# A change to a kernel

A Trainium2 kernel in raw Bass. Each change is traced through the code before it is run; then its result is given, and at the end why.

## The inputs

From the reference program:

~~~python
D_MODEL = 1024
BATCH = 1
SEQ = 256
DEPTH = 2
D_FF = 4 * D_MODEL
NORM_EPS = 1e-6
N_EVEN = (DEPTH + 1) // 2
N_ODD = DEPTH // 2
GDN_HEADS = 8
GDN_HEAD_DIM = 64
GDN_WIDTH = GDN_HEADS * GDN_HEAD_DIM
GDN_CONV = 4
GDN_CHUNK = 64
SC_WIDTH = D_MODEL - GDN_WIDTH
SC_CONV = 3
EVEN_IN = 4 * GDN_WIDTH + 2 * GDN_HEADS + 3 * SC_WIDTH
NSA_HEADS = 16
NSA_HEAD_DIM = D_MODEL // NSA_HEADS
NSA_KV_GROUPS = 4
NSA_HPG = NSA_HEADS // NSA_KV_GROUPS
NSA_KV_WIDTH = NSA_KV_GROUPS * NSA_HEAD_DIM
CMP_BLOCK = 32
CMP_STRIDE = 16
CMP_HIDDEN = 256
SEL_BLOCK = 64
N_SELECT = 16
WINDOW = 512
Q_BLOCK = 128
ODD_IN = NSA_HEADS * NSA_HEAD_DIM + 6 * NSA_KV_WIDTH + 3 * NSA_HEADS
ROPE_THETA = 500000.0
ROPE_DIM = NSA_HEAD_DIM // 4
N_A = DEPTH // 2
N_B = DEPTH - N_A
D_FF_2 = ((8 * D_MODEL // 3 + 127) // 128) * 128
FFN_RES_SCALE = 0.5
D_A = 2 * D_MODEL
CHUNK = 128
SGU_GROUPS = 8
SGU_GROUP_DIM = D_A // SGU_GROUPS
SB_HEADS = 16
SB_HEAD_DIM = D_MODEL // SB_HEADS
SB_KV_HEADS = 4
def setup_inputs(seed=0):
    out = dict(first_inputs(seed))
    for name, value in second_inputs(seed + 1).items():
        if name != "x":
            out[name + "_2"] = value
    return out
def setup_inputs(seed=0):
    import zlib
    import numpy as np
    out = dict(_drawn_inputs(seed))
    spreads = {}
    factors = {'mix_norm': 3.625,
     'mlp_norm': 12.65,
     'final_norm': 4.569,
     'ev_o_norm': 41.98,
     'od_cmp_pos': 17.961,
     'ffn_norm_2': 3.967,
     'mix_norm_2': 4.007,
     'a_ln_g_2': 35.484,
     'a_ln_b_2': 34.894,
     'a_b_s_2': 4.92,
     'kv_norm_2': 21.305,
     'final_norm_2': 8.404}
    for name, (base, spread) in spreads.items():
        noise = np.random.default_rng([zlib.crc32(name.encode()), seed]).standard_normal(out[name].shape)
        drawn = base * np.exp(spread * noise) if base else spread * noise
        out[name] = jnp.asarray(drawn.astype(out[name].dtype))
    for name, factor in factors.items():
        out[name] = (out[name] * factor).astype(out[name].dtype)
    return out
~~~

## The kernel

This version passes the check below. Parts that the changes do not touch are left out, as marked.

~~~python
from contextlib import ExitStack
import concourse.bass as bass
from concourse import mybir
F32 = mybir.dt.float32
F32R = mybir.dt.float32r
ACT = mybir.ActivationFunctionType
ALU = mybir.AluOpType
AXX = mybir.AxisListType.X
P = 128
T = 256
TT = T // P
D = 1024
DK = D // P
NB = 512
PK = 4
PANEL = PK * NB
RING = 4
# ... lines 18 to 21 left out
KB = 1024
# ... lines 23 to 40 left out
        self.name, self.kt, self.blocks = name, kt, blocks
        self.per = -(-kt // PK)
        self.panel, self.block = panel, block
def lay_out_products(layers):
    owner = {"ev": "mix0", "od": "mix1"}
    out, panel, block = {}, 0, 0
    for name, kt, blocks in PRODUCTS:
        head = name.split("_")[0]
        if owner.get(head, head) not in layers:
# ... lines 50 to 54 left out
def const_table():
    import numpy as np
    c, cols = {}, []
    def put(name, a):
        a = np.asarray(a, np.float32).reshape(P, -1)
        start = sum(x.shape[1] for x in cols)
        c[name] = (start, start + a.shape[1])
        cols.append(a)
# ... lines 63 to 73 left out
        half = 1 << (level - 1)
# ... lines 75 to 80 left out
    put("cmp_add", np.where(seen, 0, -BIG))
    put("cmp_mul", seen)
    inv = np.float32(500000.0) ** (-np.arange(0, 16, 2, dtype=np.float32) / np.float32(16))
    ang = tok.astype(np.float32) * inv.astype(np.float32)[None, None, :]
    put("cos", np.cos(ang, dtype=np.float32))
# ... lines 86 to 93 stand in the diff
CONST_WIDTH = max(b for _, b in CONST_AT.values())
CONST_FIRST = CONST_AT["neg_half"][1]
def build(nc, dram, layers=LAYERS):
    prod, panels = lay_out_products(layers)
    at, t, x, r = {}, 0, 0, 0
    hidden_batches = {"mlp": FF // NB, "ffn": FF2 // 256}
    for layer in layers:
        at[layer] = (t, x, r)
# ... lines 102 to 104 left out
        elif layer in ("fin1", "fin2"):
            x, r = x + 2, r + 1
        elif kind in hidden_batches:
# ... lines 108 to 111 left out
    for layer in layers:
        hidden_before[layer] = count
        count += hidden_batches.get(layer[:3], 0)
    following = dict(zip(layers, layers[1:]))
    def early_norm(layer):
        nxt = following.get(layer)
        return nxt if layer[:3] != "fin" and nxt in NORMS else None
# ... lines 119 to 121 left out
    with ExitStack() as ctx:
        def sb(name, shape, dt=F32):
            return ctx.enter_context(nc.sbuf_tensor(name, shape, dt))
        def sem(name):
            return ctx.enter_context(nc.semaphore(name))
# ... lines 127 to 132 left out
        raw = sb("raw", [P, RING, PANEL])
        w_hi = sb("w_hi", [P, 2, PANEL], F32R)
        w_lo = sb("w_lo", [P, 2, PANEL], F32R)
        x_sb = sb("x_sb", [P, TT, D])
        h_hi = sb("h_hi", [P, DK, T], F32R)
        h_lo = sb("h_lo", [P, DK, T], F32R)
# ... lines 139 to 147 left out
        def view(name, shape, at_byte, dt=F32):
            return nc.alloc_sbuf_tensor_at(name, shape, dt, offset=arena_at + at_byte)
# ... lines 150 to 225 left out
        ns_cst = view("ns_cst", [P, 4, TT * 16], 51 * KB)
        ns_kcv = view("ns_kcv", [P, TT, 8, 2, 64], 60 * KB)
        kv_tm = view("kv_tm", [P, TT, NB], 92 * KB)
# ... lines 229 to 235 stand in the diff
        tps = ps[:, 4:6, :].rearrange("p b n -> p (b n)").rearrange("p (f t) -> p f t", t=T)
        def cst(name):
            a, b = CONST_AT[name]
            return const[:, a:b]
        ident = cst("ident")
        two = {b: ps[:, b:b + 2, :] for b in range(0, 8, 2)}
        raw_full = [sem(f"raw_full{i}") for i in range(RING)]
        hi_ready = sem("hi_ready")
        lo_ready = sem("lo_ready")
        w_used = sem("w_used")
# ... lines 246 to 263 left out
        y_hi = sem("y_hi")
        y_lo = sem("y_lo")
# ... lines 266 to 364 left out
        ns_w = sem("ns_w")
        ns_tp = sem("ns_tp")
        ns_ts = sem("ns_ts")
# ... lines 368 to 386 stand in the diff
            if layer[:3] in hidden_batches:
                h0 = hidden_before[layer]
                read[layer + "_up"] = (act_tm, 2 * h0, 2) if layer[:3] == "mlp" else (tm_ready, h0, 1)
# ... lines 390 to 402 left out
        block = ctx.enter_context(nc.Block())
        mixers = [a for a in layers if a in ("mix0", "mix1", "sb")]
        normed = [a for a in layers if a in NORMS]
        def y_before(layer):
            return TT * mixers.index(layer)
# ... lines 408 to 420 stand in the diff
                if wait_lo is not None:
                    sp.wait_ge(lo_ready, wait_lo)
                sp.dma_start(raw[:, slot, :], dram["stream"][panel, :, :]).then_inc(raw_full[slot], 16)
            sp.dma_start(const[:, 0:CONST_FIRST], dram["const"][:, 0:CONST_FIRST]).then_inc(params_loaded, 16)
            sp.dma_start(norm_t[:, :, :], dram["norm_t"]).then_inc(params_loaded, 16)
            sp.dma_start(x_sb[:, :, 0:NB], dram["x"][:, :, 0:NB]).then_inc(x_loaded, 16)
            load(0, 0, None)
            sp.dma_start(x_sb[:, :, NB:], dram["x"][:, :, NB:]).then_inc(x2_loaded, 16)
# ... lines 429 to 441 left out
            if "fin2" in layers:
                n = at["fin2"][1]
                for half in range(2):
                    cols = slice(half * NB, (half + 1) * NB)
                    sp.wait_ge(x_ready, n + half + 1)
                    sp.dma_start(dram["out"][:, :, cols], x_sb[:, :, cols]).then_inc(out_stored, 16)
# ... lines 448 to 454 left out
        def _(pe):
            def multiply(q, b, bs, i, j, a_hi, a_lo, k_at=0, halves=(0, 1)):
# ... lines 457 to 544 left out
            def in_product(layer, q, between={}):
                enter(layer, q)
                for b in range(1, q.blocks):
                    for j in range(q.per):
                        multiply(q, b, b, 0, j, h_hi, h_lo)
                        if b + 0.5 * j in between:
                            between[b + 0.5 * j]()
            def out_product(layer, q):
                for b in range(q.blocks):
                    for j in range(q.per):
                        if b == 1 and j == 1 and early_norm(layer):
                            norm_batch(early_norm(layer), 0)
                        if b == 0:
                            pe.wait_ge(y_lo, y_banks(layer, TT) - (1 if j == 0 and layer != "mix0" else 0))
                        multiply(q, b, b, 0, j, h_hi, h_lo)
# ... lines 560 to 568 left out
            def spatial_gating():
                q, out = prod["sgu_in"], prod["sgu_out"]
                t0 = at["sgu"][0] + 2
                def mix(pair):
                    if pair:
                        pe.wait_ge(sgu_s, TT * pair)
                    for tt in range(TT):
                        for g in range(2):
                            at_col = (2 * pair + g) * 256
# ... lines 578 to 603 left out
            def stick_breaking():
                q, out = prod["sb_q"], prod["sb_out"]
                def keys_t():
                    pe.wait_ge(sb_copied, 2)
                    pe.wait_ge(t_lo, at["sb"][0] + 2)
                    for n in range(2):
                        for f in range(2):
                            for tt in range(TT):
# ... lines 612 to 674 stand in the diff
                    pe.wait_ge(gd_in, TT * (n + 1))
                    if n == 0:
# ... lines 677 to 683 left out
                def gate_rows():
                    pe.wait_ge(gd_split, 2)
                    for tt in range(TT):
                        rows = slice(tt * P, (tt + 1) * P)
                        for k in range(DK):
                            hi, lo = gd_wab_hi[:, k * 16:(k + 1) * 16], gd_wab_lo[:, k * 16:(k + 1) * 16]
                            dst = ps[:, 6, tt * 16:(tt + 1) * 16]
# ... lines 691 to 694 left out
                def gate_sums():
                    pe.wait_ge(gd_gg, 1)
                    g = gd_g[:, 5, :, :].rearrange("p t h -> p (t h)")
                    for n, name in enumerate(("cum", "chunk", "even", "odd")):
                        done = pe.matmul(ps[:, 7, n * 16:(n + 1) * 16], cst(name), g, start=(n == 0), stop=True,
                                         skip_group_check=True)
# ... lines 701 to 833 left out
                def query_t(n, bank, done_sem):
                    for f in range(2):
                        for tt in range(TT):
                            at_col = NS_COL["q"] + (2 * n + f) * P
                            done = pe.transpose(ps[:, bank, f * T + tt * P:f * T + (tt + 1) * P],
                                                ns_tm[:, tt, at_col:at_col + P], ident)
                    done.then_inc(done_sem, 1)
# ... lines 841 to 986 left out
        def _(act):
            def split(q, b, bs, i, j):
                static = q.panel + q.per * bs + j
                panel = q.panel + q.per * b + j
                half = min(PK, q.kt - PK * j) // 2 * NB
                act.wait_ge(raw_full[static % RING], 16 * (static // RING + 1) + 16 * i)
                if static >= 2:
                    act.wait_ge(w_used, panel - 1)
                for s in range(2):
                    part = slice(s * half, (s + 1) * half)
                    act.activation(w_hi[:, static % 2, part], raw[:, static % RING, part],
                                   ACT.Copy).then_inc(hi_ready, 1)
            def norm_store(layer, half):
# ... lines 1000 to 1016 left out
                                   accum_out=ss[:, tt:tt + 1]).then_inc(ss_ready, 1)
            def enter(layer, q):
# ... lines 1019 to 1025 stand in the diff
                if at[layer][1]:
                    split(q, 0, 0, 0, 1)
                norm_store(layer, 1)
                if not at[layer][1]:
                    split(q, 0, 0, 0, 1)
# ... lines 1031 to 1036 left out
            def hidden_layer(layer, f_count):
                up, down = prod[layer + "_up"], prod[layer + "_down"]
                t0 = at[layer][0] + 2
                def evacuate(b, bs):
                    act.wait_ge(w_used, up.panel + up.per * (b + 1))
                    bank = acc[(up.block + bs) % 2]
                    for tt in range(TT):
                        if f_count == 4:
                            done = act.activation(tm[:, tt, :], bank[tt], ACT.Relu, scale=rstd[:, tt:tt + 1])
                        else:
                            done = act.activation(tm[:, tt, 0:256], bank[tt][:, 0:256], ACT.Silu,
                                                  scale=rstd[:, tt:tt + 1])
                        done.then_inc(act_tm, 1)
                def store_t(b):
                    act.wait_ge(tps_ready, t0 + b + 1)
                    act.activation(hid_hi2[:, bass.ds(b * (f_count * T), f_count * T)],
                                   tps[:, 0:f_count, :].rearrange("p f t -> p (f t)"), ACT.Copy).then_inc(t_hi, 1)
# ... lines 1054 to 1093 left out
            def copy_block(q, dst, done_sem, func=ACT.Copy):
                def evacuate(b):
                    act.wait_ge(w_used, q.panel + q.per * (b + 1))
                    for tt in range(TT):
                        act.activation(dst(tt, b), acc[(q.block + b) % 2][tt], func,
                                       scale=rstd[:, tt:tt + 1]).then_inc(done_sem, 1)
                return evacuate
            def out_product(layer, q):
                for b in range(q.blocks):
                    for j in range(q.per):
                        if b or j >= 2:
                            split(q, b, b, 0, j)
                next_norm(layer, q.panel + q.per + 1)
# ... lines 1107 to 1110 left out
            def store_y(layer, tt, tiles=8, bank=4):
                n = y_before(layer) + tt
                if layer == "mix0":
                    act.wait_ge(y_tps, n + 1)
                for k in range(tiles // 4):
                    act.activation(h_hi[:, 4 * k:4 * k + 4, tt * P:(tt + 1) * P],
                                   ps[:, bank + k, :].rearrange("p (f t) -> p f t", t=P), ACT.Copy).then_inc(y_hi, 1)
            def spatial_gating():
# ... lines 1119 to 1121 left out
                def evacuate(b):
                    act.wait_ge(w_used, q.panel + q.per * (b + 1))
                    for tt in range(TT):
                        sums = {"accum_out": v_sums[:, tt, b:b + 1]} if b < 4 else {}
                        act.activation(sgu_z[:, tt, b * NB:(b + 1) * NB], acc[(q.block + b) % 2][tt],
                                       ACT.Gelu_apprx_tanh, scale=rstd[:, tt:tt + 1], **sums).then_inc(sgu_in, 1)
# ... lines 1128 to 1142 left out
                for b in range(out.blocks):
                    for j in range(out.per):
                        if b == 0:
                            act.wait_ge(tps_ready, t0 + j + 1)
                            act.activation(hid_hi2[:, 4 * j * T:4 * (j + 1) * T], tps.rearrange("p f t -> p (f t)"),
                                           ACT.Copy).then_inc(t_hi, 1)
                            if j + 1 < out.per:
                                split(out, b, b, 0, j + 1)
                        else:
                            if j == 3 and early_norm("sgu"):
                                norm_store(early_norm("sgu"), 0)
# ... lines 1154 to 1201 stand in the diff
                    act.wait_ge(w_used, q.panel + q.per * (b + 1))
                    if 0 < b < 6:
                        act.wait_ge(gd_tp, b)
                    for tt in range(TT):
                        dst, func = (tm[:, tt, :], ACT.Copy) if b < 6 else (gd_z[:, tt, :], ACT.Silu)
                        act.activation(dst, acc[(q.block + b) % 2][tt], func, scale=rstd[:, tt:tt + 1]).then_inc(gd_in, 1)
                def store(n):
                    if n == 4:
                        return
                    dst = (gd_x[:, 0:4, 3:], gd_x[:, 4:8, 3:], gd_x[:, 8:12, 3:], gd_ch[:, :, 2:], None, gd_b[:, :, :])[n]
# ... lines 1212 to 1214 left out
                    act.activation(dst, tps, ACT.Copy).then_inc(gd_ts, 1)
# ... lines 1216 to 1219 left out
                def between(b):
# ... lines 1221 to 1223 left out
                    if b == 1:
                        act.wait_ge(gd_params, 16 * 6)
                        act.activation(gd_wab_hi[:, :], gd_wab[:, :], ACT.Copy).then_inc(gd_split, 1)
                    if b == 4:
                        act.activation(gd_a_log[:, :], gd_a_log[:, :], ACT.Exp).then_inc(gd_ge, 1)
                        act.wait_ge(gd_ga, 1)
                        act.activation(gd_g[:, 2, :, :], gd_g[:, 2, :, :], ACT.Exp, scale=-1.0).then_inc(gd_ge, 1)
                        act.activation(gd_g[:, 3, :, :], gd_g[:, 1, :, :], ACT.Exp, scale=-1.0).then_inc(gd_ge, 1)
# ... lines 1232 to 1307 left out
                def store_keys(br, banks):
                    for par in range(2):
                        rows = slice(64 * par, 64 * par + 64)
                        done = act.activation(ns_kt[rows, par, br, :, :].rearrange("p g t -> p (g t)"),
                                              two[banks][rows].rearrange("p b n -> p (b n)"), ACT.Copy)
                    done.then_inc(ns_rts, 1)
# ... lines 1314 to 1371 left out
        def _(dve):
            def split(q, b, bs, i, j):
                static = q.panel + q.per * bs + j
                panel = q.panel + q.per * b + j
                half = min(PK, q.kt - PK * j) // 2 * NB
                for s in range(2):
                    part = slice(s * half, (s + 1) * half)
                    dve.wait_ge(hi_ready, 2 * panel + s + 1)
                    dve.tensor_tensor(w_lo[:, static % 2, part], raw[:, static % RING, part],
                                      w_hi[:, static % 2, part].bitcast(F32), ALU.subtract).then_inc(lo_ready, 1)
            def norm_store(layer, half):
# ... lines 1383 to 1385 left out
                for f in range(4):
# ... lines 1387 to 1391 left out
                    done = dve.scalar_tensor_tensor(h_lo[:, k, :], tps[:, f, :], norm_t[:, n, k:k + 1],
                                                    h_hi[:, k, :].bitcast(F32), ALU.mult, ALU.subtract)
                done.then_inc(t_lo, 1)
            pending = []
            def residual():
# ... lines 1397 to 1403 stand in the diff
                    dve.scalar_tensor_tensor(cols, bank[tt], scale, cols, ALU.mult, ALU.add).then_inc(x_ready, 1)
            def enter(layer, q):
# ... lines 1406 to 1413 stand in the diff
                    split(q, 0, 0, 0, 1)
                norm_store(layer, 1)
                if not at[layer][1]:
                    split(q, 0, 0, 0, 1)
                if layer == "kv" and early_norm(layer):
# ... lines 1419 to 1421 left out
            def hidden_layer(layer, f_count, scale):
                up, down = prod[layer + "_up"], prod[layer + "_down"]
                t0 = at[layer][0] + 2
                h0 = hidden_before[layer]
                def evacuate(b, bs):
# ... lines 1427 to 1438 left out
                def store_t(b):
                    dve.wait_ge(t_hi, t0 + b + 1)
                    cols = bass.ds(b * (f_count * T), f_count * T)
                    dve.tensor_tensor(hid_lo2[:, cols], tps[:, 0:f_count, :].rearrange("p f t -> p (f t)"),
                                      hid_hi2[:, cols].bitcast(F32), ALU.subtract).then_inc(t_lo, 1)
# ... lines 1444 to 1502 left out
            def store_y(layer, tt, tiles=8, bank=4):
                for k in range(tiles // 4):
                    dve.wait_ge(y_hi, y_banks(layer, tt) + k + 1)
                    cols = (slice(None), slice(4 * k, 4 * k + 4), slice(tt * P, (tt + 1) * P))
                    dve.tensor_tensor(h_lo[cols], ps[:, bank + k, :].rearrange("p (f t) -> p f t", t=P),
                                      h_hi[cols].bitcast(F32), ALU.subtract).then_inc(y_lo, 1)
            def spatial_gating():
# ... lines 1510 to 1512 left out
                for b in range(1, q.blocks):
# ... lines 1514 to 1522 left out
                    if b == 6:
                        dve.wait_ge(sgu_rs, 3)
                        dve.wait_ge(sgu_params, 64)
                        for tt in range(TT):
# ... lines 1527 to 1532 left out
                            dve.tensor_tensor(v, v, ln_rows[:, 1, :], ALU.add).then_inc(sgu_v, 1)
                            if tt == 0:
                                split(q, 7, 7, 0, 0)
                def gate(pair):
                    dve.wait_ge(sgu_in, TT * (5 + pair))
                    for tt in range(TT):
                        dve.wait_ge(sgu_mix, TT * pair + tt + 1)
# ... lines 1540 to 1544 left out
                def store(j):
                    dve.wait_ge(t_hi, t0 + j + 1)
                    dve.tensor_tensor(sgu_lo[:, 4 * j:4 * (j + 1), :], tps, hid_hi[:, 4 * j:4 * (j + 1), :].bitcast(F32),
                                      ALU.subtract).then_inc(t_lo, 1)
# ... lines 1549 to 1555 left out
                split(out, 0, 0, 0, 2)
                gate(3)
                store(2)
                split(out, 0, 0, 0, 3)
                store(3)
# ... lines 1561 to 1609 stand in the diff
                ins.then_inc(dve_step, 1)
                dve.wait_ge(dve_step, taken[0])
            def each_head(ap):
# ... lines 1613 to 1615 left out
            def delta_rule():
                q, out = prod["ev_in"], prod["ev_out"]
                def convolve(n):
# ... lines 1619 to 1622 left out
                    for tap in range(4):
                        for f in range(4 * n, 4 * n + 4):
                            src, dst, w = gd_x[:, f, tap:tap + T], gd_c[:, f, :], gd_cw[:, f, tap:tap + 1]
# ... lines 1626 to 1923 left out
        def _(pool):
# ... lines 1925 to 2001 left out
            def sparse_attention():
                if at["mix1"][1]:
                    pool.wait_ge(x_ready, at["mix1"][1])
                for dst, name in ((ns_w1[:, :, :, :], "ns_w1"), (ns_w2k[:, :, :], "ns_w2k"), (ns_w2v[:, :, :], "ns_w2v"),
                                  (ns_wg[:, :], "ns_wg"), (ns_pos[:, :, :], "ns_pos")):
                    pool.dma_start(dst, dram[name]).then_inc(ns_params, 16)
# ... lines 2008 to 2012 left out
                for k, col in enumerate((NS_COL["ks"], NS_COL["kw"])):
# ... lines 2014 to 2022 left out
                    for tt in range(TT):
                        pool.tensor_tensor(x1[:, tt], ns_krot[:, 0, tt], ns_krot[:, 1, tt], ALU.subtract).then_inc(ns_krope, 1)
                        pool.tensor_tensor(x2[:, tt], ns_krot[:, 2, tt], ns_krot[:, 3, tt], ALU.add).then_inc(ns_krope, 1)
                    pool.wait_ge(ns_krope, 14 * k + 12)
# ... lines 2027 to 2032 stand in the diff
                    pool.tensor_copy(sb_kd[:, :, :, half, :], heads).then_inc(sb_copied, 1)
            for layer in layers:
# ... lines 2035 to 2038 left out
                    sparse_attention()
                    continue
                inverse_rms(layer)
                if layer == "sgu":
                    spatial_gating()
                if layer == "sb":
                    copy_keys()
                if layer == "fin1":
                    pool.wait_ge(x_ready, at[layer][1] + TT)
                    if "fin2" in layers:
                        pool.dma_start(row[:, :], dram["fin_rows"][1:2, :].partition_broadcast(P)).then_inc(row2_loaded, 16)
def lay_out(a, layers=LAYERS):
    import numpy as np
    def panels(w, gated=False):
        w = np.asarray(w)
        k, n = w.shape
        if gated:
            w = w.reshape(k, 2, n // 512, 256).transpose(0, 2, 1, 3).reshape(k, n)
        kt, blocks = k // P, n // NB
        per = -(-kt // PK)
# ... lines 2059 to 2064 stand in the diff
    od_main = np.concatenate([od[:, 1024:1536], od[:, 0:1024], od[:, 1536:2560]], 1)
    ev_main = np.concatenate([ev[:, 0:1536], ev[:, 2576:3088], ev[:, 3088:3600], ev[:, 2064:2576], ev[:, 1536:2048]], 1)
    sgu = np.asarray(a["a_w_in_2"])[0]
    weights = {
# ... lines 2069 to 2072 left out
        "sgu_in": np.concatenate([sgu[:, 2048:], sgu[:, :2048]], 1), "sgu_out": a["a_w_out_2"][0],
        "kv": a["w_kv_2"], "sb_q": a["b_w_q_2"][0], "sb_out": a["b_w_o_2"][0],
    }
    for i in range(2):
# ... lines 2077 to 2083 stand in the diff
        "ffn11": a["ffn_norm_2"][1][1], "sgu": a["mix_norm_2"][0], "sb": a["mix_norm_2"][1], "kv": a["kv_norm_2"],
    }
    norm_t = np.stack([np.asarray(norms[n]).reshape(DK, P).T for n in NORMS], 1)
    x = np.asarray(a["x"]).reshape(TT, P, D).transpose(1, 0, 2)
# ... lines 2088 to 2115 left out
~~~

## The check

Each version is built for the chip and then run in the instruction-level simulator with its race detector on. The run must end, and the outputs must be finite and agree with the reference within bounds. A version can fail by a data race, a semaphore race, a deadlock, NaN or inf, wrong values, a read of memory that it has not written, or a refusal by the build. The simulator fills memory that was never written with NaN and refuses most reads of bytes that still belong to an earlier tile. The race detector takes semaphore waits and drains, with what follows from them, as order. Queue order serves between TensorE's matmuls and transposes, except in the row-tile case below; on another engine it does not order a compute instruction's write after an earlier compute instruction's read, whatever the distance. It also counts as data races, when nothing orders them, two engines on one PSUM bank and 32-partition quadrant, reads included; two matmuls from different row tiles of one tiling mode into one bank and quadrant; and two Pool instructions in which different Q7 cores both read or both write the same 16 partitions, the cores being counted from each operand's start partition. A wait on an engine's compute instruction covers its earlier compute instructions. Most reads of SBUF or PSUM bytes last written under another tensor's name are refused, padding included.

## Change 1, to the kernel above

~~~diff
--- before.py
+++ after.py
@@ -86,8 +86,8 @@
     put("sin", np.sin(ang, dtype=np.float32))
     put("earlier", p < f)
     put("not_earlier", np.where(p < f, 0, -BIG))
-    put("suffix", p >= f)
-    put("ones", np.ones((P, P)))
+    put("neg_suffix", -1.0 * (p >= f))
+    put("neg_ones", -np.ones((P, P)))
     put("upto", p <= f)
     return np.concatenate(cols, axis=1), c
 CONST_AT = const_table()[1]
@@ -229,7 +229,10 @@
         sb_q = view("sb_q", [P, TT, D], 0)
         sb_qt = view("sb_qt", [P, 8, T], 8 * KB)
         sb_kt = view("sb_kt", [P, 4, T], 16 * KB)
-        sb_s = view("sb_s", [P, 8, 2, 2, 256], 40 * KB)
+        sb_soft = view("sb_soft", [P, 6, NB], 40 * KB)
+        sb_w = view("sb_w", [P, 6, NB], 52 * KB)
+        sb_eye = view("sb_eye", [P, P], 80 * KB, mybir.dt.bfloat16)
+        sb_mask = view("sb_mask", [P, P], 80 * KB + 256, mybir.dt.bfloat16)
         sb_kd = view("sb_kd", [P, TT, 4, 2, 64], 76 * KB)
         ps = ctx.enter_context(nc.psum_tensor("ps", [P, 8, NB], F32))
         acc = [[ps[:, 2 * b + t, :] for t in range(TT)] for b in range(2)]
@@ -368,19 +371,21 @@
         ns_pv = sem("ns_pv")
         kv_in = sem("kv_in")
         sb_copied = sem("sb_copied")
+        sb_bf = sem("sb_bf")
         sb_in = sem("sb_in")
         sb_tp = sem("sb_tp")
         sb_ts = sem("sb_ts")
         sb_z = sem("sb_z")
-        sb_zm = sem("sb_zm")
+        sb_far = sem("sb_far")
+        sb_zfar = sem("sb_zfar")
         sb_abs = sem("sb_abs")
         sb_ex = sem("sb_ex")
         sb_ln = sem("sb_ln")
         sb_sp = sem("sb_sp")
         sb_rev = sem("sb_rev")
-        sb_arg = sem("sb_arg")
         sb_a = sem("sb_a")
         sb_av = sem("sb_av")
+        sb_first = sem("sb_first")
         read = {}
         for layer in layers:
             t0, x0, _ = at[layer]
@@ -408,13 +413,13 @@
         def y_banks(layer, tt=0):
             before = sum(TT * (1 if a == "mix0" else 2) for a in mixers[:mixers.index(layer)])
             return before + tt * (1 if layer == "mix0" else 2)
-        sb_rows = [(g, qt) for qt in range(TT) for g in range(4)]
-        sb_units = [(g, qt, kt) for g, qt in sb_rows for kt in range(qt, -1, -1)]
         ns_units = [(tt, br, g) for tt in range(TT) for br in range(2) for g in range(4)]
         NS_COL = {"kc": 0, "vc": 256, "q": 512, "ks": 1536, "vs": 1792, "kw": 2048, "vw": 2304}
         def steps(first, blocks):
             pairs = (blocks - first) // 2
             return pairs, first + 2 * pairs
+        def out_block(i, s):
+            return s if i == 3 else 1 - s
         @block.sync
         def _(sp):
             def load(slot, panel, wait_lo):
@@ -612,63 +617,112 @@
                                 done = pe.transpose(ps[:, 4 + n, f * T + tt * P:f * T + (tt + 1) * P],
                                                     sb_kd[:, tt, 2 * n + f].rearrange("p r d -> p (r d)"), ident)
                         done.then_inc(sb_tp, 1)
-                def query_t(block):
+                def query_t(block, banks):
                     pe.wait_ge(sb_in, TT * (block + 1))
-                    for n in (2 * block, 2 * block + 1):
-                        pe.wait_ge(sb_ts, n + 1)
+                    for n in range(2):
                         for f in range(2):
                             for tt in range(TT):
-                                done = pe.transpose(ps[:, 4 + n % 2, f * T + tt * P:f * T + (tt + 1) * P],
-                                                    sb_q[:, tt, (2 * n + f) * P:(2 * n + f + 1) * P], ident)
+                                at_col = (4 * block + 2 * n + f) * P
+                                done = pe.transpose(banks[n][:, f * T + tt * P:f * T + (tt + 1) * P],
+                                                    sb_q[:, tt, at_col:at_col + P], ident)
                         done.then_inc(sb_tp, 1)
-                in_product("sb", q, {1: keys_t, 1.5: lambda: query_t(0)})
-                query_t(1)
-                def scores(u):
-                    g, qt, kt = sb_units[u]
-                    if u >= 2:
-                        pe.wait_ge(sb_zm, u - 1)
+                def scores(g):
+                    pe.wait_ge(sb_ts, 4 + 2 * (g // 2))
+                    if g:
+                        pe.wait_ge(sb_a, 3 * g)
+                    def product(bank, half, par, qt, kt, first):
+                        rows = slice(64 * par, 64 * par + 64)
+                        return pe.matmul(ps[:, bank, half * 256:half * 256 + 256], sb_kt[rows, g, kt * P:(kt + 1) * P],
+                                         sb_qt[rows, 2 * g:2 * g + 2, qt * P:(qt + 1) * P], start=first, stop=True,
+                                         skip_group_check=True)
+                    def mask(bank):
+                        pe.matmul(ps[:, bank, :], sb_eye[:, :], sb_mask[:, :].unsqueeze(1).broadcast_to([P, 4, P]),
+                                  start=False, stop=True, skip_group_check=True).then_inc(sb_z, 1)
+                    product(6, 0, 0, 1, 0, True).then_inc(sb_far, 1)
+                    product(5, 0, 1, 1, 1, True)
+                    product(4, 0, 0, 1, 1, True)
+                    product(5, 1, 1, 0, 0, False)
+                    product(4, 1, 0, 0, 0, False)
+                    pe.wait_ge(sb_far, g + 1)
+                    far = product(6, 1, 1, 1, 0, False)
+                    mask(4)
+                    mask(5)
+                    far.then_inc(sb_zfar, 1)
+                def suffix_sums(g):
+                    at_soft = 3 * g % 6
+                    for i in range(3):
+                        pe.wait_ge(sb_sp, 3 * g + i + 1)
+                        if i == 2:
+                            pe.matmul(ps[:, 6, :], cst("neg_ones"), sb_soft[:, at_soft:at_soft + 2, 0:256], start=False,
+                                      stop=True, skip_group_check=True)
+                        pe.matmul(ps[:, 4 + i, :], cst("neg_suffix"), sb_soft[:, at_soft + i, :], start=False, stop=True,
+                                  skip_group_check=True).then_inc(sb_rev, 1)
+                def values(g):
+                    if g:
+                        pe.wait_ge(y_lo, y_banks("sb") + g)
+                    for i, half, par, qt, kt in ((0, 0, 0, 1, 1), (1, 0, 1, 1, 1), (0, 1, 0, 0, 0), (1, 1, 1, 0, 0),
+                                                 (2, 0, 0, 1, 0), (2, 1, 1, 1, 0)):
+                        pe.wait_ge(sb_a, 3 * g + i + 1)
+                        dst = ps[64 * par:64 * par + 64, 7, :].rearrange("p (j t) -> p j t", t=T)
+                        done = pe.matmul(dst[:, :, qt * P:(qt + 1) * P], kv_tm[:, kt, 256 + g * 64:256 + (g + 1) * 64],
+                                         sb_w[:, (3 * g + i) % 6, half * 256:half * 256 + 256],
+                                         start=(kt == qt == 1), stop=True, skip_group_check=True)
+                    done.then_inc(sb_av, 1)
+                def out_part(i, s, parts=(0, 1)):
+                    b = out_block(i, s)
+                    if i == 0:
+                        pe.wait_ge(sb_in, TT * 2)
                         pe.wait_ge(sb_ts, 6)
-                    else:
-                        pe.wait_ge(sb_ts, 4)
-                    for par in range(2):
-                        rows = slice(64 * par, 64 * par + 64)
-                        done = pe.matmul(ps[:, 2 * (u % 2) + par, 0:256], sb_kt[rows, g, kt * P:(kt + 1) * P],
-                                         sb_qt[rows, 2 * g:2 * g + 2, qt * P:(qt + 1) * P], start=True, stop=True)
-                    done.then_inc(sb_z, 1)
-                def suffix_sums(u):
-                    g, qt, kt = sb_units[u]
-                    pe.wait_ge(sb_sp, u + 1)
-                    if u >= 2:
-                        pe.wait_ge(sb_arg, u - 1)
-                    carry = kt < qt
-                    done = pe.matmul(ps[:, 4 + u % 2, :], cst("suffix"), sb_s[:, u % 8, 1, :, :], start=True, stop=not carry)
-                    if carry:
-                        done = pe.matmul(ps[:, 4 + u % 2, :], cst("ones"), sb_s[:, (u - 1) % 8, 1, :, :], start=False, stop=True)
-                    done.then_inc(sb_rev, 1)
-                def values(u):
-                    g, qt, kt = sb_units[u]
-                    pe.wait_ge(sb_a, u + 1)
-                    if g == 0 and kt == qt and qt:
-                        pe.wait_ge(y_lo, y_banks("sb", qt))
-                    for par in range(2):
-                        done = pe.matmul(ps[64 * par:64 * par + 64, 6 + g // 2, g % 2 * 256:g % 2 * 256 + 256],
-                                         kv_tm[:, kt, 256 + g * 64:256 + (g + 1) * 64], sb_s[:, u % 8, 0, par, :],
-                                         start=(kt == qt and g % 2 == 0), stop=True, skip_group_check=True)
-                    done.then_inc(sb_av, 1)
-                n = len(sb_units)
-                for u in range(4):
-                    scores(u)
-                for p in range(n // 2 + 1):
-                    for u in (2 * p, 2 * p + 1):
-                        if u < n:
-                            suffix_sums(u)
-                    for u in (2 * p, 2 * p + 1):
-                        if u + 4 < n:
-                            scores(u + 4)
-                    if p:
-                        values(2 * p - 2)
-                        values(2 * p - 1)
-                out_product("sb", out)
+                    pe.wait_ge(y_lo, y_banks("sb") + i + 1)
+                    panel = out.panel + i
+                    pe.wait_ge(lo_ready, 2 * panel + s + 1)
+                    for kk in parts:
+                        k = 2 * i + kk
+                        hi = w_hi[:, panel % 2, (2 * s + kk) * NB:(2 * s + kk + 1) * NB]
+                        lo = w_lo[:, panel % 2, (2 * s + kk) * NB:(2 * s + kk + 1) * NB]
+                        for tt in range(TT):
+                            rows = slice(tt * P, (tt + 1) * P)
+                            bank = acc[(out.block + b) % 2][tt]
+                            pe.matmul(bank, h_hi[:, k, rows], hi, start=(k == 0), stop=False)
+                            pe.matmul(bank, h_hi[:, k, rows], lo, start=False, stop=False)
+                            done = pe.matmul(bank, h_lo[:, k, rows], hi, start=False, stop=(k == 7))
+                    if 1 in parts:
+                        if s == 1:
+                            done.then_inc(w_used, 1)
+                        elif i == 3:
+                            done.then_inc(sb_first, 1)
+                enter("sb", q)
+                keys_t()
+                multiply(q, 1, 1, 0, 0, h_hi, h_lo, halves=(0,))
+                query_t(0, (ps[:, 6, :], ps[:, 7, :]))
+                multiply(q, 1, 1, 0, 0, h_hi, h_lo, halves=(1,))
+                pe.wait_ge(sb_bf, 2)
+                scores(0)
+                multiply(q, 1, 1, 0, 1, h_hi, h_lo, halves=(0,))
+                suffix_sums(0)
+                multiply(q, 1, 1, 0, 1, h_hi, h_lo, halves=(1,))
+                values(0)
+                scores(1)
+                query_t(1, acc[q.block % 2])
+                out_part(0, 0)
+                suffix_sums(1)
+                out_part(0, 1)
+                values(1)
+                scores(2)
+                out_part(1, 0)
+                suffix_sums(2)
+                out_part(1, 1)
+                values(2)
+                scores(3)
+                out_part(2, 0)
+                suffix_sums(3)
+                out_part(2, 1, (0,))
+                values(3)
+                out_part(2, 1, (1,))
+                out_part(3, 0)
+                out_part(3, 1, (0,))
+                norm_batch(early_norm("sb"), 0)
+                out_part(3, 1, (1,))
             def delta_rule():
                 q, out = prod["ev_in"], prod["ev_out"]
                 def block_t(n):
@@ -1019,7 +1073,7 @@
                 if at[layer][1] == 0:
                     act.wait_ge(params_loaded, 32)
                     norm_store(layer, 0)
-                if following.get("kv") != layer:
+                if layer not in (following.get("kv"), following.get("sb")):
                     split(q, 0, 0, 0, 0)
                 if layer not in early and at[layer][1]:
                     norm_store(layer, 0)
@@ -1154,48 +1208,72 @@
                             split(out, b, b, 0, j)
             def stick_breaking():
                 q, out = prod["sb_q"], prod["sb_out"]
-                def store_t(first):
-                    for n in range(first, first + 2):
+                evacuate = copy_block(q, lambda tt, b: sb_q[:, tt, b * NB:(b + 1) * NB], sb_in)
+                def store_keys():
+                    for n in range(2):
                         act.wait_ge(sb_tp, n + 1)
-                        if n >= 2:
-                            done = act.activation(sb_qt[:, 2 * n - 4:2 * n - 2, :].rearrange("p f t -> p (f t)"),
-                                                  ps[:, 4 + n % 2, :], ACT.Copy)
-                        else:
-                            done = act.activation(sb_kt[:, 2 * n:2 * n + 2, :].rearrange("p f t -> p (f t)"),
-                                                  ps[:, 4 + n % 2, :], ACT.Copy)
-                        done.then_inc(sb_ts, 1)
-                in_product("sb", q, out, copy_block(q, lambda tt, b: sb_q[:, tt, b * NB:(b + 1) * NB], sb_in),
-                           {1: lambda: store_t(2)}, lambda: store_t(0))
-                store_t(4)
-                n = len(sb_units)
+                        act.activation(sb_kt[:, 2 * n:2 * n + 2, :].rearrange("p f t -> p (f t)"), ps[:, 4 + n, :],
+                                       ACT.Copy, scale=0.125).then_inc(sb_ts, 1)
+                def store_queries(block, banks):
+                    act.wait_ge(sb_tp, 2 * block + 4)
+                    for n in range(2):
+                        done = act.activation(sb_qt[:, 4 * block + 2 * n:4 * block + 2 * n + 2, :].rearrange("p f t -> p (f t)"),
+                                              banks[n], ACT.Copy)
+                        if block == 0 or n == 1:
+                            done.then_inc(sb_ts, 1 if block == 0 else 2)
+                def split_part(i, s):
+                    panel = out.panel + i
+                    act.wait_ge(raw_full[panel % RING], 16 * (panel // RING + 1))
+                    act.wait_ge(w_used, panel - 1)
+                    part = slice(2 * s * NB, 2 * (s + 1) * NB)
+                    act.activation(w_hi[:, panel % 2, part], raw[:, panel % RING, part], ACT.Copy).then_inc(hi_ready, 1)
                 def soft_exp(u):
-                    soft = sb_s[:, u % 8, 1, :, :].rearrange("p a b -> p (a b)")
+                    soft = sb_soft[:, u % 6, :]
                     act.wait_ge(sb_abs, u + 1)
                     act.activation(soft, soft, ACT.Exp, scale=-1.0).then_inc(sb_ex, 1)
                 def soft_log(u):
-                    soft = sb_s[:, u % 8, 1, :, :].rearrange("p a b -> p (a b)")
+                    soft = sb_soft[:, u % 6, :]
                     act.wait_ge(sb_ex, u + 1)
                     act.activation(soft, soft, ACT.Ln, bias=1.0).then_inc(sb_ln, 1)
                 def weights(u):
-                    z = sb_s[:, u % 8, 0, :, :].rearrange("p a b -> p (a b)")
-                    act.wait_ge(sb_arg, u + 1)
-                    act.activation(z, z, ACT.Exp).then_inc(sb_a, 1)
-                for p in range(-1, n // 2 + 1):
-                    for u in (2 * p + 2, 2 * p + 3):
-                        if u < n:
-                            soft_exp(u)
-                    if p == 3:
-                        act.wait_ge(sb_av, 4)
-                        store_y("sb", 0, bank=6)
-                    for u in (2 * p - 2, 2 * p - 1):
-                        if u >= 0:
-                            weights(u)
-                    for u in (2 * p + 2, 2 * p + 3):
-                        if u < n:
-                            soft_log(u)
-                act.wait_ge(sb_av, n)
-                store_y("sb", 1, bank=6)
-                out_product("sb", out)
+                    act.wait_ge(sb_rev, u + 1)
+                    if u >= 6:
+                        act.wait_ge(sb_av, u // 3 - 1)
+                    act.activation(sb_w[:, u % 6, :], ps[:, 4 + u % 3, :], ACT.Exp).then_inc(sb_a, 1)
+                def group(g):
+                    split_part(g, 0)
+                    soft_exp(3 * g)
+                    soft_exp(3 * g + 1)
+                    soft_log(3 * g)
+                    soft_exp(3 * g + 2)
+                    soft_log(3 * g + 1)
+                    soft_log(3 * g + 2)
+                    split_part(g, 1)
+                    for i in range(3):
+                        weights(3 * g + i)
+                def store_group(g):
+                    act.wait_ge(sb_av, g + 1)
+                    act.activation(h_hi[:, 2 * g:2 * g + 2, :].rearrange("p f t -> p (f t)"), ps[:, 7, :],
+                                   ACT.Copy).then_inc(y_hi, 1)
+                enter("sb", q)
+                act.preload_act_table_set("natural_log_exp_and_others")
+                split(q, 1, 1, 0, 0)
+                evacuate(0)
+                store_keys()
+                split(q, 1, 1, 0, 1)
+                store_queries(0, (ps[:, 6, :], ps[:, 7, :]))
+                group(0)
+                evacuate(1)
+                store_group(0)
+                store_queries(1, acc[q.block % 2])
+                group(1)
+                store_group(1)
+                group(2)
+                store_group(2)
+                group(3)
+                store_group(3)
+                split(prod[following["sb"] + "_up"], 0, 0, 0, 0)
+                norm_store(early_norm("sb"), 0)
             def delta_rule():
                 q, out = prod["ev_in"], prod["ev_out"]
                 def evacuate(b):
@@ -1397,7 +1475,10 @@
                 if not pending:
                     return
                 q, b, scale = pending.pop()
-                dve.wait_ge(w_used, q.panel + q.per * (b + 1))
+                if q.name == "sb_out" and b == 0:
+                    dve.wait_ge(sb_first, 1)
+                else:
+                    dve.wait_ge(w_used, q.panel + q.per * (b + 1))
                 bank = acc[(q.block + b) % 2]
                 for tt in range(TT):
                     cols = x_sb[:, tt, b * NB:(b + 1) * NB]
@@ -1406,8 +1487,9 @@
                 if at[layer][1] == 0:
                     dve.wait_ge(params_loaded, 32)
                     norm_store(layer, 0)
-                split(q, 0, 0, 0, 0)
-                residual()
+                if layer != following.get("sb"):
+                    split(q, 0, 0, 0, 0)
+                    residual()
                 if layer not in early and at[layer][1]:
                     norm_store(layer, 0)
                 if at[layer][1]:
@@ -1561,49 +1643,45 @@
                 out_product("sgu", out, wait_first=4)
             def stick_breaking():
                 q, out = prod["sb_q"], prod["sb_out"]
-                in_product("sb", q, out)
-                n = len(sb_units)
-                def masked_scores(u):
-                    g, qt, kt = sb_units[u]
-                    z, soft = sb_s[:, u % 8, 0, :, :], sb_s[:, u % 8, 1, :, :]
-                    dve.wait_ge(sb_z, u + 1)
-                    if u >= 8:
-                        dve.wait_ge(sb_av, u - 7)
-                    src = ps[:, 2 * (u % 2):2 * (u % 2) + 2, 0:256]
-                    if kt == qt:
-                        for par in range(2):
-                            done = dve.scalar_tensor_tensor(
-                                z[:, par, :].rearrange("p (h t) -> p h t", t=P), src[:, par, :].rearrange("p (h t) -> p h t", t=P), 0.125,
-                                cst("not_earlier").unsqueeze(1).broadcast_to([P, 2, P]), ALU.mult, ALU.add)
+                def split_part(i, s):
+                    panel = out.panel + i
+                    part = slice(2 * s * NB, 2 * (s + 1) * NB)
+                    dve.wait_ge(hi_ready, 2 * panel + s + 1)
+                    dve.tensor_tensor(w_lo[:, panel % 2, part], raw[:, panel % RING, part],
+                                      w_hi[:, panel % 2, part].bitcast(F32), ALU.subtract).then_inc(lo_ready, 1)
+                def absolute(u):
+                    if u % 3 < 2:
+                        dve.wait_ge(sb_z, 2 * (u // 3) + u % 3 + 1)
                     else:
-                        done = dve.tensor_scalar(z, src, 0.125, None, ALU.mult)
-                    done.then_inc(sb_zm, 1)
-                    dve.wait_ge(sb_zm, u + 1)
-                    dve.scalar_tensor_tensor(soft, z, -1.0, z, ALU.mult, ALU.max).then_inc(sb_abs, 1)
+                        dve.wait_ge(sb_zfar, u // 3 + 1)
+                    if u >= 6:
+                        dve.wait_ge(sb_rev, 3 * (u // 3) - 3)
+                    z = ps[:, 4 + u % 3, :]
+                    dve.scalar_tensor_tensor(sb_soft[:, u % 6, :], z, -1.0, z, ALU.mult, ALU.max).then_inc(sb_abs, 1)
                 def softplus(u):
-                    z = sb_s[:, u % 8, 0, :, :].rearrange("p a b -> p (a b)")
-                    soft = sb_s[:, u % 8, 1, :, :].rearrange("p a b -> p (a b)")
+                    soft = sb_soft[:, u % 6, :]
                     dve.wait_ge(sb_ln, u + 1)
-                    dve.scalar_tensor_tensor(soft, z, 0.0, soft, ALU.max, ALU.add).then_inc(sb_sp, 1)
-                def log_weights(u):
-                    z = sb_s[:, u % 8, 0, :, :].rearrange("p a b -> p (a b)")
-                    dve.wait_ge(sb_rev, u + 1)
-                    dve.tensor_tensor(z, z, ps[:, 4 + u % 2, :], ALU.subtract).then_inc(sb_arg, 1)
-                for u in range(4):
-                    masked_scores(u)
-                for p in range(n // 2):
-                    pair = (2 * p, 2 * p + 1)
-                    for u in pair:
-                        softplus(u)
-                    for u in pair:
-                        log_weights(u)
-                    if p == 3:
-                        store_y("sb", 0, bank=6)
-                    for u in pair:
-                        if u + 4 < n:
-                            masked_scores(u + 4)
-                store_y("sb", 1, bank=6)
-                out_product("sb", out)
+                    dve.scalar_tensor_tensor(soft, ps[:, 4 + u % 3, :], 0.0, soft, ALU.max, ALU.add).then_inc(sb_sp, 1)
+                enter("sb", q)
+                split(q, 1, 1, 0, 0)
+                split(q, 1, 1, 0, 1)
+                for g in range(4):
+                    for i in range(3):
+                        absolute(3 * g + i)
+                    split_part(g, 0)
+                    for i in range(3):
+                        softplus(3 * g + i)
+                    split_part(g, 1)
+                    dve.wait_ge(y_hi, y_banks("sb") + g + 1)
+                    cols = (slice(None), slice(2 * g, 2 * g + 2), slice(None))
+                    dve.tensor_tensor(h_lo[cols].rearrange("p f t -> p (f t)"), ps[:, 7, :],
+                                      h_hi[cols].rearrange("p f t -> p (f t)").bitcast(F32), ALU.subtract).then_inc(y_lo, 1)
+                split(prod[following["sb"] + "_up"], 0, 0, 0, 0)
+                pending.append((out, 0, 1.0))
+                residual()
+                norm_store(early_norm("sb"), 0)
+                pending.append((out, 1, 1.0))
+                residual()
             taken = [0]
             def step(ins):
                 taken[0] += 1
@@ -2027,6 +2105,8 @@
                     for half in range(2):
                         pool.tensor_copy(ns_kd[:, k, :, :, half, :], heads).then_inc(ns_krope, 1)
             def copy_keys():
+                pool.tensor_copy(sb_eye[:, :], ident).then_inc(sb_bf, 1)
+                pool.tensor_copy(sb_mask[:, :], cst("not_earlier")).then_inc(sb_bf, 1)
                 pool.wait_ge(kv_in, TT)
                 heads = kv_tm[:, :, 0:256].rearrange("p t (h d) -> p t h d", d=64)
                 for half in range(2):
@@ -2059,6 +2139,10 @@
         out = np.zeros((blocks, per * PK, P, NB), np.float32)
         out[:, :kt] = w.reshape(kt, P, blocks, NB).transpose(2, 0, 1, 3)
         return out.reshape(blocks, per, PK, P, NB).transpose(0, 1, 3, 2, 4).reshape(blocks * per, P, PANEL)
+    def panels_by_rows(w):
+        w = np.asarray(w).reshape(4, 2, P, 2, NB).transpose(0, 3, 2, 1, 4).copy()
+        w[:3] = w[:3, ::-1]
+        return w.transpose(0, 2, 1, 3, 4).reshape(4, P, PANEL)
     prod, _ = lay_out_products(layers)
     ev = np.asarray(a["ev_w_in"])[0]
     od = np.asarray(a["od_w_in"])[0]
@@ -2077,7 +2161,8 @@
         for j in range(2):
             weights[f"ffn{i}{j}_up"] = a["ffn_w_in_2"][i][j]
             weights[f"ffn{i}{j}_down"] = a["ffn_w_out_2"][i][j]
-    stream = np.concatenate([panels(weights[n], n.startswith("ffn") and n.endswith("up")) for n in prod])
+    stream = np.concatenate([panels_by_rows(weights[n]) if n == "sb_out" else
+                             panels(weights[n], n.startswith("ffn") and n.endswith("up")) for n in prod])
     norms = {
         "mix0": a["mix_norm"][0], "mlp0": a["mlp_norm"][0], "mix1": a["mix_norm"][1], "mlp1": a["mlp_norm"][1],
         "ffn00": a["ffn_norm_2"][0][0], "ffn01": a["ffn_norm_2"][0][1], "ffn10": a["ffn_norm_2"][1][0],
~~~

### Trace

1. The diff, hunk by hunk.
- `const_table`: "suffix" and "ones" become "neg_suffix" and "neg_ones", same widths.
- Views: `sb_s` goes. `sb_soft` [6,512] fp32 is at 40 KB, `sb_w` at 52 KB, bf16 `sb_eye` at 80 KB and `sb_mask` at 80 KB + 256.
- Semaphores: `sb_bf`, `sb_far`, `sb_zfar`, `sb_first` in; `sb_zm`, `sb_arg` out. `sb_units` becomes `out_block`.
- PE: scores, mask and suffix sums accumulate in banks 4 to 6, values in bank 7, output product split by panel halves.
- ACT `enter` and DVE `enter`: the layer after sb skips its first split, which is now made inside sb.
- ACT and DVE `stick_breaking`: rewritten around banks 4 to 7; `residual` waits on `sb_first` for block 0.
- Pool: two bf16 copies. Host: `panels_by_rows` for `sb_out`.

2. Views. `sb_soft` is 6*512*4 = 12 KB, 40 to 52 KB; `sb_w` is 52 to 64 KB. `sb_kd` is 4 KB, 76 to 80 KB; `sb_eye` and `sb_mask` take 256 bytes each above it, and `kv_tm` starts at 92 KB. No overlap appears among these names. The earlier owner of 80 KB is in left-out lines. The Pool copies follow `inverse_rms(layer)`, whose body is also left out.

3. Could `scores` break the row-tile rule? Bank 4 takes only par 0 and bank 5 only par 1. Bank 6 takes par 0, then par 1 after `pe.wait_ge(sb_far, g + 1)`, so a completed increment separates its two row tiles. The mask matmul uses K = 128, a different tiling mode. This one is closed by the `sb_far` wait.

4. Written bits. `product(4, 0, ..., True)` clears bank 4; the second half finds clear bits and overwrites; the mask and suffix matmuls then add. Bank 5 behaves alike, and so does bank 6, except that it takes no mask matmul and the "neg_ones" and suffix matmuls add there. In `values`, `kt == qt == 1` is true for the first write of par 0 and of par 1, in separate quadrants. The qt 0 columns overwrite, and the kt 0 far terms add onto qt 1. These agree with the Trainium skill's PSUM page on `first_mm`.

5. Algebra. Keys carry scale 0.125. The suffix result is z minus the sum of softplus over p >= f. Bank 6 adds "neg_ones" times half 0 of units 0 and 1, which are par 0 and par 1 at qt 1, kt 1. `3 * g % 6` gives 0, 3, 0, 3, matching `u % 6`. Correct on paper, provided `sb_soft` starts as |z|.

6. Slot reuse. `absolute(6)` waits `sb_rev` 3, so suffix sums of group 0 have read slots 0 to 2. `absolute(9)` waits 6. `weights(6)` waits `sb_av` 1, and `weights(9)` waits 2. `scores(1)` waits `sb_a` 3 before rewriting banks 4 to 6. Bank 7 is rewritten in `values(g)` after `y_lo` reaches base + g; DVE's read follows ACT's through `y_hi`.

7. Is there a cycle among PE, ACT and DVE? `sb_tp` runs 2, 4, 6 against `store_queries` waits 4 and 6. `sb_ts` runs 1, 2, 3, 4, 6 against waits 4 and 6. PE's `out_part(0, 0)` needs `sb_in` 4, `sb_ts` 6 and `y_lo` base + 1. ACT gives these by `evacuate(1)`, `store_group(0)` and `store_queries(1)`, all before `group(1)`. `split_part(i, 0)` waits `w_used` at `out.panel + i - 1`; for i = 2 that is `out.panel + 1`, raised by `out_part(0, 1)`, which PE issues earlier. For the split after sb, `out.panel + 3` comes from `out_part(2, 1, (1,))`. No cycle.

8. Output product. For i < 3, s = 0 means block 1; at i = 3, s = 0 means block 0. `w[:3] = w[:3, ::-1]` makes the same swap in the weights, and columns `(2 * s + kk) * NB` match the final layout. Block 0 ends at `out_part(3, 0)`, which raises `sb_first`; `residual` reads it then. `norm_batch` uses banks 4 and 5 only after `values(3)` waited for `sb_a` 12.

9. `h_hi` reuse: `store_group(0)` waits `sb_av` 1, raised after the last q-product matmul that reads `h_hi`. The early norm's k 0 to 3 writes come after output parts that read those k. No race is visible.

10. Operand legality on DVE. The old `absolute` step read `z` from `sb_s`, in SBUF. The new lines are `z = ps[:, 4 + u % 3, :]` and `dve.scalar_tensor_tensor(sb_soft[:, u % 6, :], z, -1.0, z, ALU.mult, ALU.max)`. Is either operand outside PSUM? For u = 0 both are bank 4, for u = 4 both bank 5, for u = 11 both bank 6. Both are tensor inputs; only -1.0 is a scalar. The Trainium skill's PSUM page says a VectorE instruction may take at most one tensor input from PSUM, and that a second reads as zeros without an error. Neither exemption there covers `scalar_tensor_tensor`.

11. Consequence. The instruction breaks the operand rule on all 12 units. If a builder check covers the rule, it stops the build. If the program runs with the silicon's behaviour, `soft` becomes max(-z, 0). For z = 1 the softplus would be 1 + ln 2 = 1.69 in place of 1.31, a finite wrong value. Which of the two comes first depends on whether the rule is checked, which the printed lines do not show.

12. Neighbours: `softplus` has one PSUM input and one SBUF input, which is legal. The `h_lo` subtraction has `ps[:, 7, :]` and SBUF `h_hi`, legal. The mask matmul has two bf16 SBUF operands into fp32 PSUM, legal. The Pool copies touch SBUF only.

13. Weighing. Order, slots, counts and layout close in the printed lines. The one fault is the double PSUM input of `absolute`, independent of schedule. A refusal by the build would come before any value is computed, so it ranks first; wrong values are the next possibility, and a pass needs both the builder and the simulator to ignore the rule.

Verdict before the run: the build refuses it (chance of passing: 24 in 100).

### Result

The version was refused by the build.

~~~text
AssertionError: scalar_tensor_tensor: in0 and in1 cannot both be in PSUM; an instruction reads at most one non-scalar input from PSUM (copy one to SBUF first)
  line 1449, in build: @block.vector
  line 1993, in _: stick_breaking()
  line 1670, in stick_breaking: absolute(3 * g + i)
  line 1660, in absolute: dve.scalar_tensor_tensor(sb_soft[:, u % 6, :], z, -1.0, z, ALU.mult, ALU.max).then_inc(sb_abs, 1)
~~~

## Trying a fix

Step 10 found this fault. The message names `scalar_tensor_tensor` with in0 and in1 both in PSUM, raised at line 1660 in `absolute`. Both tensor inputs are `z = ps[:, 4 + u % 3, :]`. Forming the absolute value requires one input to be an SBUF copy, ordered by a wait.

~~~diff
--- before.py
+++ after.py
@@ -1230,5 +1230,5 @@
                 def soft_exp(u):
                     soft = sb_soft[:, u % 6, :]
-                    act.wait_ge(sb_abs, u + 1)
+                    act.wait_ge(sb_abs, 2 * u + 2)
                     act.activation(soft, soft, ACT.Exp, scale=-1.0).then_inc(sb_ex, 1)
                 def soft_log(u):
@@ -1658,5 +1658,8 @@
                         dve.wait_ge(sb_rev, 3 * (u // 3) - 3)
                     z = ps[:, 4 + u % 3, :]
-                    dve.scalar_tensor_tensor(sb_soft[:, u % 6, :], z, -1.0, z, ALU.mult, ALU.max).then_inc(sb_abs, 1)
+                    soft = sb_soft[:, u % 6, :]
+                    dve.tensor_scalar(soft, z, -1.0, None, ALU.mult).then_inc(sb_abs, 1)
+                    dve.wait_ge(sb_abs, 2 * u + 1)
+                    dve.tensor_tensor(soft, z, soft, ALU.max).then_inc(sb_abs, 1)
                 def softplus(u):
                     soft = sb_soft[:, u % 6, :]
~~~

Each patched instruction reads one PSUM tensor. The first leaves -z in `sb_soft`, the wait orders that write, and the second takes the maximum with z. `sb_abs` now rises twice per unit, so `soft_exp` waits for `2 * u + 2`. PE leaves the bank alone until `sb_sp`, so the second read is covered. The main risk is a fault that the refusal hid, in the broadcast mask matmul, the reuse of 80 KB or the handover to the next layer. Chance of passing: 69 in 100.

The patched version passed the check.

With the operand rule kept, the check found no further fault, in the mask matmul, the 80 KB views or the handover either; the patched version was not run on a chip. The patch cures the fault and gives up the single-instruction absolute value for two with a wait between. "Forming the absolute value requires one input to be an SBUF copy" is too strong: the patch stores -z, and a one-input ScalarE function would need neither.

## Why change 1 failed

The rule is printed in the message, and the Trainium skill's PSUM page states it too: a VectorE instruction takes at most one tensor input from PSUM, pointer scalars not counted. Before the change the same form read `z` from `sb_s`, a view in SBUF, where `masked_scores` had put the scaled scores. Dropping that copy and reading the scores straight from PSUM removed what kept the double use of `z` legal.

On a chip. The build refuses this version, so no program exists and nothing reaches a chip.

The trace in hindsight. The forecast was right, and step 10 decided it. Step 7 is false where it says of `sb_in` 4, `sb_ts` 6 and `y_lo` base + 1 that "ACT gives these": VectorE increments `y_lo`, in its `h_lo` subtraction, after waiting for the `y_hi` that `store_group(0)` raises. Its finding of no cycle does not depend on that, and the patched version ran to its end. Step 11's 1.69 against 1.31 recounts, but is not run. Its open doubt, whether the builder checks the rule, is settled by the message. Steps 8 and 9 lean on the left-out bodies of `norm_batch` and `norm_store`, and step 2 leaves the earlier owner of 80 KB open, so step 13 claims too much where it says that order and slots "close in the printed lines". No separate second fault was named, and the run of the patched version showed none.

To carry over. When a change moves a VectorE operand from SBUF to PSUM, recheck each instruction that reads it, including one that passes the same tensor twice: at most one non-scalar input may come from PSUM.
